# A change to a kernel

A Trainium2 kernel in Tile. Each change is traced through the code before it is run; then its result is given, and at the end why.

## The inputs

From the reference program:

~~~python
D_MODEL = 1024
BATCH = 1
SEQ = 256
DEPTH = 2
BLOCK = 128
NORM_EPS = 1e-6
SWA_WINDOW = 128
SWA_HEADS = 4
SWA_KV_HEADS = 2
SWA_HEAD_DIM = 64
CONV_WIDTH = 256
CONV_K = 3
MLA_HEADS = 4
MLA_Q_RANK = 256
MLA_KV_RANK = 128
MLA_NOPE_DIM = 64
MLA_ROPE_DIM = 32
MLA_V_DIM = 64
ROPE_THETA = 10000.0
SB_HEADS = 4
SB_HEAD_DIM = 64
GROUP_WIDTH = 256
N_GROUPS = 4
D_MIX = GROUP_WIDTH * N_GROUPS
A_Q = SWA_HEADS * SWA_HEAD_DIM
A_KV = SWA_KV_HEADS * SWA_HEAD_DIM
SB_W = SB_HEADS * SB_HEAD_DIM
IN_SIZES = (A_Q, A_KV, A_KV,
            CONV_WIDTH, CONV_WIDTH, CONV_WIDTH,
            MLA_Q_RANK, MLA_KV_RANK, MLA_ROPE_DIM,
            SB_W, SB_W, SB_W,
            D_MIX)
D_IN = int(sum(IN_SIZES))
SPLIT_IDX = [int(v) for v in np.cumsum(IN_SIZES)[:-1]]
N_META = 16
DN_HEADS = 4
DN_DK = 128
DN_DV = 128
DN_KEY = DN_HEADS * DN_DK
DN_VAL = DN_HEADS * DN_DV
CONV_W = 4
CHUNK = 64
SA_HEADS = 8
SA_DH = 64
SA_W = SA_HEADS * SA_DH
IDX_HEADS = 8
IDX_DH = 64
K_MAX = 256
def setup_inputs(seed=0):
    out = dict(first_inputs(seed))
    for name, value in second_inputs(seed + 1).items():
        if name != "x":
            out[name + "_2"] = value
    return out
def setup_inputs(seed=0):
    import zlib
    import numpy as np
    out = dict(_drawn_inputs(seed))
    spreads = {}
    factors = {'attn_sinks': 2.828,
     'conv_b': 4.582,
     'mla_q_norm': 2.947,
     'dn_norm_g_2': 8.0,
     'b_grp_2': 8.0,
     'b_rtr_2': 7.144}
    for name, (base, spread) in spreads.items():
        noise = np.random.default_rng([zlib.crc32(name.encode()), seed]).standard_normal(out[name].shape)
        drawn = base * np.exp(spread * noise) if base else spread * noise
        out[name] = __import__('jax').numpy.asarray(drawn.astype(out[name].dtype))
    for name, factor in factors.items():
        out[name] = (out[name] * factor).astype(out[name].dtype)
    return out
~~~

## The kernel

This version passes the check below. Parts that the changes do not touch are left out, as marked.

~~~python
import numpy as np
import concourse.bass as bass
import concourse.tile as tile
from concourse import mybir
F = mybir.dt.float32
FR = mybir.dt.float32r
BF = mybir.dt.bfloat16
I32 = mybir.dt.int32
AF = mybir.ActivationFunctionType
OP = mybir.AluOpType
AX = mybir.AxisListType
PSUM = bass.MemoryType.PSUM
NEG = -1.0e30
D = 1024
TM1 = 256
CAP = 64
MAIN = 64
EPS = 1e-6
WARM0 = 20
ASIDE = ({0: (0,), 1: (), 2: ()}, {1: (), 2: ()})
EARLY = (0, 0), (0, 1)
RING2 = 12, 13
FIRSTW = 3
PIECE = 512
WARM3 = 16, 16
WARM2 = 24, 10, 10
WARM1 = 8
GORD = (1, 3, 2, 0)
SEQ = (1, "conv", 3, 2, 0)
PAIRS = [*range(0, 16), *range(32, 48), *range(16, 32), *range(48, 64)]
SWAP = [(i + 16) % 32 for i in range(32)]
def _consts():
# ... lines 33 to 43 left out
    same = (j // 64) == (i // 64)
# ... lines 45 to 61 left out
    c["i32"] = np.broadcast_to(np.arange(32), (128, 32))
    c["slot"] = np.where(np.arange(128)[:, None] % 64 >= MAIN, -7, 0) + (2 * np.arange(16)[None, :] + np.arange(128)[:, None] // 64) * 512 + np.arange(128)[:, None] % 64
    freq = 10000.0 ** (-np.arange(16, dtype=np.float32) / np.float32(16))
    c["freq"] = np.broadcast_to(freq.astype(np.float32), (128, 16))
    return {k: np.ascontiguousarray(np.asarray(v, np.float32)) for k, v in c.items()}
_C = _consts()
MASKS = ["lt", "causal_neg", "window_neg", "dn_a", "dn_l", "lev1", "lev2", "lev4", "lev8", "lev16", "lev32", "lev1t", "ident"]
FIRST = ["freq", "eps6", "one", "ident"]
# ... lines 70 to 73 left out
NFIRST = sum(_COFF[_k][1] for _k in FIRST)
CONST = np.concatenate([_C[_k] for _k in _COFF], 1)
CMASK = np.concatenate([_C[_k] for _k in MASKS], 1)
# ... lines 77 to 89 left out
TT = ((0, 16), (16, 144), (144, 272))
ALPHA = float((2.0 * 2) ** 0.25)
def _cols(w, idx):
    return w[:, idx].reshape(8, 128, len(idx)).transpose(1, 0, 2).reshape(128, -1)
# ... lines 94 to 148 left out
    order = ["iq", "dk", "dq", "dv", "dz", "sk", "sq", "sv"]
# ... lines 150 to 168 left out
    w13 = np.concatenate([f("w1"), f("w3")], 3)
# ... lines 170 to 172 left out
class K:
    def __init__(self, tc, ins, outs):
        self.tc, self.nc, self.ins, self.outs = tc, tc.nc, ins, outs
        self.flip = 0
        self.ring = 4
    def c(self, name):
        o, n = _COFF[name]
        return self.cst[:, o:o + n]
    def b(self, name):
        o = MASKS.index(name) * 128
        return self.mask[:, o:o + 128]
    def ps(self, tag="ps"):
        return self.pp.tile([128, 512], F, name=tag, tag=tag, bufs=4)
    def sb(self, pool):
        def make(shape, name, dt=F, tag=None, bufs=1):
            n = int(np.prod(shape[1:])) * (2 if dt == BF else 4) * bufs
            self.rec[tag or name] = max(n, self.rec.get(tag or name, 0))
            return pool.tile(shape, dt, name=name, tag=tag or name, bufs=bufs)
        self.rec = {}
        return make
    def evac(self, out, in_, eng=None):
        nc = self.nc
        if eng is None:
            self.flip ^= 1
            eng = "a" if self.flip else "v"
        if eng == "a":
            nc.scalar.copy(out, in_)
        else:
            nc.vector.tensor_copy(out, in_)
    def setup(self, ctx):
        nc, tc = self.nc, self.tc
        self.cp = ctx.enter_context(tc.tile_pool(name="const", bufs=1))
        self.wp = ctx.enter_context(tc.tile_pool(name="wring", bufs=1))
        self.rp = ctx.enter_context(tc.tile_pool(name="resid", bufs=1))
        x = [self.rp.tile([128, 1024], F, name=f"x{t}", tag=f"h{t + 1}") for t in range(2)]
        self.pp = ctx.enter_context(tc.tile_pool(name="psum", bufs=4, space=PSUM))
        self.cst = self.cp.tile([128, CONST.shape[1]], F, name="cst")
        self.pos_i = self.cp.tile([128, 2], I32, name="pos_i")
        self.vec1 = [self.cp.tile([128, V1N], F, name=f"vec1_{l}") for l in range(2)]
        self.vec2 = [self.cp.tile([128, V2N], F, name=f"vec2_{l}") for l in range(2)]
# ... lines 213 to 218 left out
        self.h0 = self.rp.tile([128, 1024], F, name="h0", tag="h0")
        self.junk = self.cp.tile([128, 512], BF, name="junk")
        self.ident = self.c("ident")
        self.mask = self.cp.tile([128, CMASK.shape[1]], BF, name="mask")
        self.identb, self.causb, self.windb = self.b("ident"), self.b("causal_neg"), self.b("window_neg")
        self.onesb = self.cp.tile([128, 128], BF, name="onesb")
        nc.vector.memset(self.onesb, 1.0)
        self.zerob = self.cp.tile([128, 128], BF, name="zerob")
        nc.vector.memset(self.zerob, 0.0)
        self.mhalf = self.cp.tile([128, 8], F, name="mhalf")
        nc.vector.memset(self.mhalf, -0.5)
        return x
    def warm(self, n):
        p = self.ps().rearrange("p (i c) -> p i c", i=4)
        for i in range(n):
            m = self.nc.tensor.matmul(p, self.zerob, self.zerob[:, None, :].to_broadcast([128, 4, 128]), start=True, stop=True)
            self.tc.keep_in_program_order(m)
    def late(self, raw):
        nc = self.nc
        nc.sync.dma_start(self.cst[:, NFIRST:], self.ins["cst"][:, NFIRST:])
        nc.sync.dma_start(self.vec1[1], self.ins["vec1"][1])
        nc.sync.dma_start(self.h0[:16], self.ins["meta"])
        for l in range(2):
            nc.sync.dma_start(self.vec2[l], self.ins["vec2"][l])
        nc.sync.dma_start(raw, self.ins["cmask"])
        nc.vector.tensor_copy(self.mask, raw)
    def wtile(self, src, cols, k=8):
        w = self.wp.tile([128, 2048], F, name="w", tag="w", bufs=self.ring)
        self.nc.sync.dma_start(w[:, :k * cols], src)
        return w[:, :k * cols].rearrange("p (k c) -> p k c", k=k)
    def wsplit(self, sb, src, cols, k=8, tags=None, aside=0):
        nc = self.nc
        n = k * cols
        w = self.wp.tile([128, 2048], F, name="w", tag="w", bufs=self.ring)
# ... lines 253 to 268 left out
    def act_set(self, name):
        return self.tc.keep_in_program_order(self.nc.scalar.preload_act_table_set(name)).ins
    def rsqrt(self, out, in_, scale, eps, mul=1.0):
        nc = self.nc
        nc.scalar.activation(out, in_, AF.Ln, bias=self.c(eps)[:in_.shape[0]], scale=scale)
        nc.scalar.activation(out, out, AF.Exp, scale=-0.5)
    def rope_tables1(self, tmp):
        nc = self.nc
        self.cs1 = self.cp.tile([128, 2, 2, 16], F, name="cs1")
# ... lines 278 to 300 left out
    def block1(self, x):
        with self.tc.tile_pool(name="act1", bufs=1, reuse_waits="tile") as ap:
# ... lines 303 to 320 left out
    def sums1(self, sb, x, t):
        ss = sb([128, 2], "ss", bufs=2)
        for hf in range(2):
            self.nc.scalar.activation(sb([128, 512], "junkx", BF, tag="bc"), x[t][:, hf * 512:(hf + 1) * 512], AF.Square,
                                      accum_out=ss[:, hf:hf + 1])
        return ss
    def rs1(self, sb, ss, n=128, eps=EPS):
        nc = self.nc
        b = sb([128, 1], "rsb", bufs=3)[:n]
        nc.vector.tensor_scalar(b, ss[:n, 0:1], 1.0 / D, eps, op0=OP.mult, op1=OP.add)
        rs = sb([128, 1], "rs", bufs=3)[:n]
        nc.scalar.activation(rs, ss[:n, 1:2], AF.Ln, bias=b, scale=1.0 / D)
        self.rooted = nc.scalar.activation(rs, rs, AF.Exp, scale=-0.5)
        return rs
    def scale1(self, sb, x, t, first=False):
# ... lines 336 to 363 left out
    def layer1(self, l, x, sb):
# ... lines 365 to 368 left out
        V = lambda k, i=0: vec[:, V1OFF[k] + i:V1OFF[k] + i + 1]
        hh, hl = self.hx
        units = ["av", 4, 0, 1, 2, 3, 5]
# ... lines 372 to 390 left out
        def fm(u, half, p=None):
            w = unit(u)
            p = self.ps("mm")[:, :256] if p is None else p
            c = slice(half * 128, half * 128 + 128)
            for j, (a, b) in enumerate(((w[0], hh), (w[0], hl), (w[1], hh))):
                for k in range(8):
                    nc.tensor.matmul(p, a[:, k, c], b[:, k], start=j == 0 and k == 0, stop=j == 2 and k == 7)
            return p
        def tm(u, t, n):
            w = unit(u)
            p = self.ps("mm")[:, :n]
            s = slice(t * 128, (t + 1) * 128)
            for j, (a, b) in enumerate(((hh, w[0]), (hl, w[0]), (hh, w[1]))):
                for k in range(8):
                    nc.tensor.matmul(p, a[:, k, s], b[:, k], start=j == 0 and k == 0, stop=j == 2 and k == 7)
            return p
# ... lines 407 to 450 left out
        def gate(g):
            p = self.ps("mm")
            for i in range(2):
                fm(9 + g, i, p[:, i * 256:(i + 1) * 256])
                if i:
                    self.silu(sg[:, 2 * g:2 * g + 2].rearrange("p i q -> p (i q)"), p, sb([128, 512], "ge"))
                yield
            here.add(("g", g))
# ... lines 459 to 475 left out
        yh, yl = sb([128, 8, 256], "yh", FR), sb([128, 8, 256], "yl", FR)
# ... lines 477 to 491 left out
        def wait(*names):
            while not all(n in here for n in names):
                yield
# ... lines 495 to 515 left out
        def softmax(t, ps, scale, sinks):
            P = (k4("P1") if t else k2("P0")).rearrange("p (h k) -> p h k", h=4)
# ... lines 518 to 566 left out
        def attend():
# ... lines 568 to 603 left out
            for i in range(2):
                H = slice(i, 4, 2)
# ... lines 606 to 642 left out
            for hp in range(2):
                H = slice(2 * hp, 2 * hp + 2)
# ... lines 645 to 672 left out
            def c_terms(h):
                r = slice(64 * (h % 2), 64 * (h % 2) + 64)
                return [(qn[r, h // 2], kn[r, h // 2]), (qr[r, h // 2], kr[r])]
# ... lines 676 to 695 left out
            def a_terms(h):
                r = slice(64 * (h // 2), 64 * (h // 2) + 64)
                return [(aq[r, h % 2], ak[r])]
# ... lines 699 to 706 left out
        def norms():
            for g in GORD:
                yield from wait(g, ("g", g))
                finish(g)
                yield
# ... lines 712 to 718 left out
        gm = self.wp.tile([128, 2048], F, name="gm", tag="w", bufs=self.ring) if l else None
        gpost = gm[:, :1024] if l else sb([128, 1024], "gpost")
        src = self.ins["npost"]
        nc.sync.dma_start(gpost, bass.AP(tensor=src.tensor, offset=src.offset + l * 1024, ap=[[0, 128], [1, 1024]]))
        mx = [k4("mxo0"), gm[:, 1024:] if l else k4("mxo1")]
        acc = {}
        def out(t, us, groups):
            for g in groups:
                for u in us:
# ... lines 728 to 733 left out
                    for j, (a, b) in enumerate(((yh, w[0]), (yl, w[0]), (yh, w[1]))):
                        for k in (2 * g, 2 * g + 1):
                            nc.tensor.matmul(o, a[:, k, s], b[:, k], start=u % 2 == 0 and (g, j, k) == (GORD[0], 0, 2 * g),
                                             stop=u % 2 == 1 and (g, j, k) == (GORD[-1], 2, 2 * g + 1))
        def sums(t, hf, ss):
            p = acc[t, hf]
            nc.scalar.activation(self.junk, p, AF.Square, accum_out=ss[:, hf:hf + 1])
            nc.vector.tensor_mul(mx[t][:, hf * 512:(hf + 1) * 512], p, gpost[:, hf * 512:(hf + 1) * 512])
        def add(t, ss):
            rs = self.rs1(small, ss)
            for hf in range(2):
                c = slice(hf * 512, (hf + 1) * 512)
                nc.vector.scalar_tensor_tensor(x[t][:, c], mx[t][:, c], rs, x[t][:, c], op0=OP.mult, op1=OP.add)
# ... lines 747 to 765 left out
        def post():
            sums(1, 0, ssq[1])
            add(1, ssq[1])
        return post
    def silu(self, out, p, e):
        nc = self.nc
        nc.scalar.activation(e, p, AF.Exp, scale=-1.0)
        nc.scalar.activation(e, e, AF.Ln, bias=self.c("one")[:e.shape[0]])
        nc.scalar.activation(e, e, AF.Exp, scale=-1.0)
        nc.vector.tensor_mul(out, e, p)
    def rpow(self, out, in_, scale, eps):
        nc = self.nc
        n = in_.shape[0]
        nc.gpsimd.tensor_scalar(out, in_, scale, eps, op0=OP.mult, op1=OP.add)
        nc.gpsimd.tensor_tensor(out, out, self.mhalf[:n, :in_.shape[1]], op=OP.pow)
    def rows(self, dst, l, name):
        src = self.ins["rows2"]
        off = src.offset + (l * 4 + ROWS2.index(name)) * 1024
        self.nc.scalar.dma_start(dst, bass.AP(tensor=src.tensor, offset=off, ap=[[0, 128], [512, 2], [1, 512]]))
        return [dst[:, 0], dst[:, 1]]
    def turned(self, h, tiles):
        res = {}
        for t in tiles:
            n = TT[t][1] - TT[t][0]
            for q in range(2):
                p = res[t, q] = self.ps()
                for c in range(4):
                    self.nc.tensor.transpose(p[:, c * 128:c * 128 + n], h[t][:n, (4 * q + c) * 128:(4 * q + c + 1) * 128],
                                             self.ident[:n, :n])
        return res
    def transposed(self, dst, h, tiles, lo=None, eng=None, got=None):
        nc = self.nc
        for (t, q), p in (got or self.turned(h, tiles)).items():
            a, b = TT[t]
            v = p.rearrange("p (c n) -> p c n", c=4)[:, :, :b - a]
            o = dst[:, 4 * q:4 * q + 4, a:b]
            if lo is None:
                self.evac(o, v, eng)
            else:
                nc.scalar.copy(o, v)
                nc.vector.tensor_sub(lo[:, 4 * q:4 * q + 4, a:b], v, o.bitcast(F))
    def spreads(self, u, s, n, between=None):
        nc = self.nc
        nm, q = s[:n, 2:3], s[:, 3:5]
        nc.vector.tensor_scalar(nm, s[:n, 0:1], s[:n, 1:2], -1.0 / D, op0=OP.add, op1=OP.mult)
        for hf in range(2):
            nc.scalar.activation(self.junk[:n], u[hf][:n], AF.Square, bias=nm, accum_out=q[:n, hf:hf + 1])
        if between:
            between(nm)
        return nm, self.rs1(self.small, q, n, 1e-5)
    def layernorm(self, items, g, b):
        nc = self.nc
        todo = []
        def scale(o, v, n, nm, aside):
            for hf in range(2):
                if hf not in aside:
                    nc.vector.scalar_tensor_tensor(o[hf], v[hf], nm, g[hf][:n], op0=OP.add, op1=OP.mult)
# ... lines 823 to 838 left out
    def block2(self, l, h):
        from contextlib import ExitStack
        last = l == 1
        with ExitStack() as ctx:
            ap = ctx.enter_context(self.tc.tile_pool(name=f"act2_{l}", bufs=1, reuse_waits="tile"))
            h1 = self.attn2(l, h, ap, last)
        with ExitStack() as ctx:
            ap = ctx.enter_context(self.tc.tile_pool(name=f"moe_{l}", bufs=1, reuse_waits="tile"))
            post = self.moe(l, h1, ap, last)
        post()
        return h1
    def attn2(self, l, h, ap, last):
        nc = self.nc
        sb = self.sb(ap)
        for tag, w, bufs in (("d2", 512, 16), ("d2m", 64, 10), ("s272", 275, 12), ("P", 432, 2), ("PT", 384, 2), ("sv", 1536, 1),
                             ("bias1", 136, 1), ("bias2", 136, 1), ("ki", 272, 1), ("misc", 272, 1), ("sml", 48, 1), ("ex", 36, 1),
                             ("m8", 8, 4), ("whi0", 2048, 1), ("wlo0", 2048, 1), ("hh", 2176, 1),
                             ("yh", 1088, 1), ("oh", 1088, 1), ("ol", 1088, 1), ("qi", 1088, 1), ("whi1", 2048, 1),
                             ("wlo1", 2048, 1), ("hl", 2176, 1), ("zo", 2176, 1), ("skq", 2176, 1), ("qkv", 3264, 1)):
            sb([128, w], tag, bufs=bufs)
        vec = self.vec2[l]
        V = lambda k, i=0, n=1: vec[:, V2OFF[k] + i:V2OFF[k] + i + n]
        self.lg = self.cp.tile([128, 3, 36], F, name="lg", tag="lg", bufs=1)
# ... lines 862 to 868 left out
        units = [("misc", 0)] + [(n, g) for n in ("dk", "dq", "dv", "dz", "iq", "sk", "sq", "sv") for g in range(2)]
# ... lines 870 to 885 left out
        def proj(p, name, i):
            w = unit(name, i // 2)
            c = slice((i % 2) * 128, (i % 2) * 128 + (80 if name == "misc" else 128))
            for j, (a, x) in enumerate(((w[0], hh), (w[0], hl), (w[1], hh))):
                for k in range(8):
                    nc.tensor.matmul(p, a[:, k, c], x[:, k], start=j == 0 and k == 0, stop=j == 2 and k == 7)
        def fm(name, i):
            p = self.ps("mm")[:, :272]
            proj(p, name, i)
            return p
# ... lines 896 to 932 left out
        def decays():
            p = self.ps()
            for i, m in enumerate(("tri_in", "blk", "top", "bot")):
                w = self.c(m) if i < 2 else self.c(m).to_broadcast([128, 128])
                if i < 2:
                    nc.tensor.matmul(p[:16, 4 * i:4 * i + 4], w[:16, :16], gg[:16, 0], start=True, stop=True)
                nc.tensor.matmul(p[:, 8 + 8 * i:16 + 8 * i], w, gg[:, 1:3].rearrange("p t h -> p (t h)"), start=True, stop=True)
            nc.vector.tensor_copy(gc[:16, 0].rearrange("p a h -> p (a h)"), p[:16, 0:8])
            nc.vector.tensor_copy(gc[:, 1:3], p[:, 8:24].rearrange("p (a t h) -> p t a h", a=2, t=2))
            nc.scalar.activation(egl, p[:, 24:40].rearrange("p (c t h) -> p t c h", c=2, t=2), AF.Exp)
# ... lines 943 to 947 left out
        def squares(i):
            c = (4, 5, 6, 7, 0, 1, 2, 3)[i]
            sq = s272("sqk")
            nc.scalar.activation(sq, qkv[:, c], AF.Square)
            for t, (a, b) in enumerate(TT):
                nc.tensor.matmul(pss[:b - a, t * 8 + c:t * 8 + c + 1], sq[:, a:b], self.c("one"), start=True, stop=True)
# ... lines 954 to 979 left out
        q0 = 16 if last else 0
        nq = 272 - q0
        def delta():
# ... lines 983 to 1003 left out
            def tile_(t):
# ... lines 1005 to 1016 left out
                E = l4("dE")
# ... lines 1018 to 1020 left out
                DA, DL = l4("DA"), l4("DL")
# ... lines 1022 to 1030 left out
                AT, LT = DA, DL
# ... lines 1032 to 1036 left out
                X, XT = l4("dX"), l4("dXT")
# ... lines 1038 to 1048 left out
                while s <= top:
# ... lines 1050 to 1052 left out
                    M = l4("dM")
                    nc.vector.tensor_mul(M[:n, :, :n], hv(pm, n)[:n], bc(f"lev{s}"))
                    yield
                    if s < top:
# ... lines 1057 to 1061 left out
                        X = X2
# ... lines 1063 to 1067 left out
                    XT = XT2
# ... lines 1069 to 1099 left out
            S = None
            for t, (a, b) in enumerate(TT):
# ... lines 1102 to 1107 left out
                for c in range(2 if t else 1):
# ... lines 1109 to 1118 left out
                    if not (t == 2 and c == 1):
# ... lines 1120 to 1129 left out
                        S = S2
# ... lines 1131 to 1148 left out
        yh = big("yh", "yh", FR)
        oh, ol = big("oh", "oh", FR), big("ol", "ol", FR)
        def select():
            rcos, rsin = self.c("rcos"), self.c("rsin")
            def rope(dst, p):
                raw = s272("raw")
                self.evac(raw, p, "a")
                t = s272("rt")
                nc.vector.stream_shuffle(t, raw, SWAP)
                nc.vector.tensor_mul(t, t, rsin)
                nc.gpsimd.tensor_mul(raw, raw, rcos)
                nc.vector.tensor_add(dst, raw, t)
# ... lines 1161 to 1230 left out
            OFF = {0: 416, 1: 0, 2: 144}
            Pm = {}
            def probs(hd):
                hp, r = hd // 2, slice(64 * (hd % 2), 64 * (hd % 2) + 64)
                P = sb([128, 432], "P", bufs=2)
# ... lines 1236 to 1256 left out
            P = probs(0)
            for hd in range(8):
# ... lines 1259 to 1268 left out
                if hd % 2:
# ... lines 1270 to 1273 left out
                    PM = s272("PM", 32)
                    self.evac(PM[:, q0:], pm[:32, q0:272])
                PT = sb([128, 384], "PT", bufs=2)
# ... lines 1277 to 1288 left out
                P = nxt
            self.yl = yl
        order = (1, 2) if last else (1, 2, 0)
        acc = {}
# ... lines 1293 to 1306 left out
        def early():
            for t in order:
                acc[0, t] = self.ps()
                yield from out(0, t, (0,))
# ... lines 1311 to 1327 left out
        yl = self.yl
# ... lines 1329 to 1333 left out
        def logits(t):
            a, b = TT[t]
            self.transposed(hT, h, [t], eng="a")
            yield
            p = self.ps()
            for k in range(8):
                nc.tensor.matmul(p[:b - a, :36], hT[:, k, a:b], wr[:, k], start=k == 0, stop=k == 7)
            nc.vector.tensor_add(self.lg[:b - a, t], p[:b - a, :36], V("brt", 0, 36)[:b - a])
            yield
        turn = {t: logits(t) for t in order}
        us = {t: sb([128, 6], "lnu_s", bufs=3) for t in order}
        for hf in range(2):
            for t in order:
                n = TT[t][1] - TT[t][0]
                if hf:
                    acc[hf, t] = self.ps("mm")
                for i, _ in enumerate(out(hf, t, (0, 1) if hf else (1,))):
                    if hf and t == order[-1] and i == 2:
                        next(turn[1])
                p = acc[hf, t]
                c = slice(hf * 512, (hf + 1) * 512)
                nc.vector.scalar_tensor_tensor(u[t][hf][:n], h[t][:n, c], ALPHA, p[:n], op0=OP.mult, op1=OP.add,
# ... lines 1356 to 1358 left out
        with self.tc.issue_after(self.rooted.ins), self.tc.issue_after(self.normed.ins):
            for t in order:
                for _ in turn[t]:
                    pass
        self.warm(WARM3[l])
        return h
    def moe(self, l, h, ap, last):
        nc = self.nc
        sb = self.sb(ap)
        tiles = (1, 2) if last else (0, 1, 2)
        T = len(tiles)
        q0 = 16 if last else 0
        nr = RING2[l]
        seq = [0]
        def wunit(src, cols, k):
            u = seq[0]
            seq[0] += 1
            u -= FIRSTW
            if u >= 0 and u % (nr + self.ring) < nr:
                w = sb([128, 2048], f"w2r{u % (nr + self.ring)}")
            else:
                w = self.wp.tile([128, 2048], F, name="w", tag="w", bufs=self.ring)
            self.tc.keep_in_program_order(nc.sync.dma_start(w, src))
            return w.rearrange("p (k c) -> p k c", k=k)
        for i in range(nr):
            sb([128, 2048], f"w2r{i}")
        lg = self.lg[:, 3 - T:]
        part = {}
        for t in tiles:
            if t:
                hi, lo = sb([128, 1024], f"hi{t}", FR), sb([128, 1024], f"lo{t}", FR)
                nc.scalar.copy(hi, h[t])
                nc.gpsimd.tensor_sub(lo, h[t], hi.bitcast(F))
                part[t] = (hi, lo)
            else:
                m = sb([48, 1024], "hi0", FR)
                nc.gpsimd.memset(m.bitcast(F), 0.0)
                nc.scalar.copy(m[:16], h[0][:16])
                nc.gpsimd.tensor_sub(m[32:48], h[0][:16], m[:16].bitcast(F))
                part[t] = (m,)
        iota = lambda n: self.c("i32")[:, None, :n].to_broadcast([128, T, n])
        S = lambda nm, n=None, dt=F: sb([128, T] + ([n] if n else []), nm, dt)
        wide = lambda x, n: x[:, :, None].to_broadcast([128, T, n])
        def first_max(x, n, m, at, hot):
            nc.vector.tensor_reduce(m, x, axis=AX.X, op=OP.max)
            c = S(f"rcand{n}", n)
            nc.vector.tensor_tensor(c, x, m[:, :, None].to_broadcast([128, T, n]), op=OP.is_equal)
            nc.vector.scalar_tensor_tensor(c, c, -64.0, iota(n), op0=OP.mult, op1=OP.add)
            nc.vector.tensor_reduce(at, c, axis=AX.X, op=OP.min)
            nc.vector.tensor_tensor(hot, c, at[:, :, None].to_broadcast([128, T, n]), op=OP.is_equal)
# ... lines 1409 to 1416 left out
        mk, at = S("rmk", 2), S("rat", 2)
# ... lines 1418 to 1438 left out
        nc.tensor.matmul(P4[:, T], ones, sel[:, T - 1], start=False, stop=False)
        if not last:
            nc.tensor.matmul(P4[:, 0], lt[:16], sel[:16, 0], start=False, stop=False)
            nc.tensor.matmul(P4[:, 1:4], ones[:16], sel[:16, 0:1].to_broadcast([16, 3, 32]), start=False, stop=False)
# ... lines 1443 to 1452 left out
        nc.vector.scalar_tensor_tensor(code, wide(ga, 2), 8.0, at, op0=OP.mult, op1=OP.add)
        nc.vector.tensor_scalar(code, code, 512.0, 64.0 * 9 * 512 - 1, op0=OP.mult, op1=OP.add)
        rk = S("rrk", 32)
        nc.vector.scalar_tensor_tensor(rk, P4[:, :T], 1.0, sel, op0=OP.add, op1=OP.mult)
        rkm = {t: rk[:, j] for j, t in enumerate(tiles)}
        if not last:
            r2 = sb([48, 32], "rrk2")
            nc.vector.tensor_copy(r2, rk[:48, 0])
            nc.vector.tensor_copy(r2[32:48], rk[:16, 0])
            rkm[0] = r2
        rows = {0: 48, 1: 128, 2: 128}
        order = [t for t in (1, 2, 0) if t in tiles]
        def onehot(g):
            OH = {}
            for t in order:
                n = rows[t]
                OH[t] = sb([n, 4, CAP], f"OH{t}", FR)
                nc.vector.tensor_tensor(OH[t], self.c("i64")[:n, None, :].to_broadcast([n, 4, CAP]),
                                        rkm[t][:n, 4 * g:4 * g + 4, None].to_broadcast([n, 4, CAP]), op=OP.is_equal)
            return OH
        OH0 = onehot(0)
        self.count(sb, P4[:, T])
        wk = sb([128, 2, T, 32], "rwork")
# ... lines 1476 to 1479 left out
        R = sb([128, 4, 272], "rowsR")
        def spread():
            for r in range(4):
                p = self.ps()
                for j, t in enumerate(tiles):
                    a, b = TT[t]
                    n = b - a
                    src = (code if r < 2 else gate)[:n, j, r % 2:r % 2 + 1]
                    nc.tensor.matmul(p[:, a:b], src.to_broadcast([n, 128]), self.ident[:n, :n], start=j == 0, stop=j == T - 1)
                self.evac(R[:, r, q0:], p[:, q0:272])
        acc = h
        pend = []
        fresh = [True]
        sums = {t: self.small([128, 6], "lns", bufs=3) for t in tiles}
        spread2 = {}
        halves = lambda x: [x[:, :512], x[:, 512:]]
        def flush(final=False):
            for t in order:
                a, b = TT[t]
                n = b - a
                for hf in range(2):
                    p = self.ps()
                    for j, (ot, ys) in enumerate(pend):
                        for m in range(2):
                            nc.tensor.matmul(p, ot[:, a:a + 128], ys[hf][m], start=j == 0 and m == 0,
                                             stop=j == len(pend) - 1 and m == 1)
                    c = slice(hf * 512, (hf + 1) * 512)
                    if fresh[0]:
                        nc.vector.scalar_tensor_tensor(acc[t][:n, c], h[t][:n, c], ALPHA, p[:n], op0=OP.mult, op1=OP.add)
                    else:
                        nc.vector.scalar_tensor_tensor(acc[t][:n, c], acc[t][:n, c], 1.0, p[:n], op0=OP.mult, op1=OP.add,
                                                       accum_out=sums[t][:n, hf:hf + 1])
                if final:
                    spread2[t] = self.spreads(halves(acc[t]), sums[t], n)
            fresh[0] = False
            pend.clear()
        def load13(i):
            return [[wunit(self.ins["w13"][l, 2 * i + s, :, q * 2048:(q + 1) * 2048], 512, 4) for q in range(2)]
                    for s in range(2)]
        def load2(i):
            return [wunit(self.ins["w2e"][l, 2 * i + s], 1024, 2) for s in range(2)]
        for g in range(8):
            OH = onehot(g) if g else OH0
            passes = [(x, OH[t]) for t in order for x in part[t]]
            xg = sb([128, 8, 4 * CAP], "xg")
            for k in range(0, 8, 2):
                p = self.ps()
                for kk in range(2):
                    for i, (x, o) in enumerate(passes):
                        nc.tensor.matmul(p[:, kk * 256:(kk + 1) * 256], x[:, (k + kk) * 128:(k + kk + 1) * 128],
                                         o.rearrange("p e c -> p (e c)"), start=i == 0, stop=i == len(passes) - 1)
                self.evac(xg[:, k:k + 2].rearrange("p k c -> p (k c)"), p)
            def first(pr, hook=None, at=4):
                i = 2 * g + pr
                w13 = load13(i)
                ph = self.ps("mm")
                for k in range(8):
                    if k == at and hook:
                        hook()
                    for s in range(2):
                        nc.tensor.matmul(ph[64 * s:64 * s + 64], xg[:, k, (2 * pr + s) * CAP:(2 * pr + s + 1) * CAP],
                                         w13[s][k // 4][:, k % 4], start=k == 0, stop=k == 7)
                ident = self.c("slot")[:, i:i + 1]
                ot = sb([128, 272], "ot", FR, bufs=2)
                o1 = sb([128, 272], "o1")
                gs = sb([128, 2], "gs", bufs=2)
                for k in range(2):
                    nc.vector.scalar_tensor_tensor(o1[:, q0:], R[:, k, q0:], ident, R[:, 2 + k, q0:], op0=OP.is_equal,
                                                   op1=OP.mult, accum_out=gs[:, k:k + 1])
                nc.vector.tensor_add(gs[:, 0:1], gs[:, 0:1], gs[:, 1:2])
                nc.vector.tensor_scalar(o1[:, q0:], R[:, 0, q0:], ident, None, op0=OP.is_equal)
                nc.vector.scalar_tensor_tensor(ot[:, q0:272], R[:, 1, q0:], ident, o1[:, q0:], op0=OP.is_equal, op1=OP.add)
                hid = sb([128, 256], "hid", bufs=2)
                nc.scalar.activation(hid, ph[:, :256], AF.Silu)
                nc.vector.scalar_tensor_tensor(hid, hid, gs[:, 0:1], ph[:, 256:], op0=OP.mult, op1=OP.mult)
                return ot, hid
            def turn(hid):
                p = self.ps()
                for f in range(2):
                    nc.tensor.transpose(p[:, f * 128:(f + 1) * 128], hid[:, f * 128:(f + 1) * 128], self.ident)
                hidT = sb([128, 2, 128], "hidT", bufs=2)
                self.evac(hidT.rearrange("p f c -> p (f c)"), p[:, :256], "a")
                return hidT
            def second(pr, ot, hidT, hook=None):
                w2 = load2(2 * g + pr)
                ys = []
                for hf in range(2):
                    if hf and hook:
                        hook()
                    p = self.ps("mm")
                    for f in range(2):
                        for s in range(2):
                            nc.tensor.matmul(p[64 * s:64 * s + 64], hidT[:, f, 64 * s:64 * s + 64],
                                             w2[s][:, f, hf * 512:(hf + 1) * 512], start=f == 0, stop=f == 1)
                    yh = sb([128, 512], "yh", FR, bufs=4)
                    yl = sb([128, 512], "yl", FR, bufs=4)
                    nc.scalar.copy(yh, p)
                    nc.vector.tensor_sub(yl, p, yh.bitcast(F))
                    ys.append((yh, yl))
                pend.append((ot, ys))
            turned = []
            o0, h0 = first(0, spread if g == 0 else None, 7)
            o1, h1 = first(1, lambda: turned.append(turn(h0)))
            second(0, o0, turned[0], lambda: turned.append(turn(h1)))
            if g == 7:
                flush()
            second(1, o1, turned[1])
            if g == 7:
                gb = self.wp.tile([128, 2, 1024], F, name="gb", tag="w", bufs=self.ring)
                src = self.ins["rows2"]
                for i in range(2):
                    off = src.offset + (l * 4 + 2 + i) * 1024
                    nc.sync.dma_start(gb[:, i], bass.AP(tensor=src.tensor, offset=off, ap=[[0, 128], [1, 1024]]))
            if g == 7:
                self.overflow(l, tiles, sb, rkm, rows, R, part, acc, q0, sums)
                nc.scalar.copy(sb([128, 1], "oid"), pend[-1][1][1][0][:, :1].bitcast(F))
                self.act_set("natural_log_exp_and_others")
            flush(g == 7)
        def post():
            self.layernorm([(acc[t], halves(acc[t]), sums[t], TT[t][1] - TT[t][0], spread2[t], ASIDE[l][t]) for t in order],
                           halves(gb[:, 0]), halves(gb[:, 1]))
        return post
    def count(self, sb, lengths):
        nc = self.nc
        mxc = sb([128, 1], "mxc")
        nc.vector.tensor_reduce(mxc, lengths, axis=AX.X, op=OP.max)
        self.rounds = (272 - MAIN + CAP - 1) // CAP
        cmp = sb([128, 5], "cmp")
        for r in range(self.rounds):
            nc.vector.tensor_scalar(cmp[:, r:r + 1], mxc, float(MAIN + CAP * r), None, op0=OP.is_gt)
        nr = sb([128, 1], "nr")
        nc.vector.tensor_reduce(nr, cmp[:, :self.rounds], axis=AX.X, op=OP.add)
        self.nri = sb([128, 1], "nri", I32)
        nc.vector.tensor_copy(self.nri, nr)
    def overflow(self, l, tiles, sb, rkm, rows, R, part, acc, q0, sums):
        nc, tc = self.nc, self.tc
        base = sb([128, 1], "obase")
        nc.vector.memset(base, float(MAIN - CAP))
        ef = sb([128, 1], "oef")
        nrv = nc.values_load(self.nri[0:1, 0:1], min_val=0, max_val=self.rounds,
                             skip_runtime_bounds_check_because="a sum of that many comparisons")
        with tc.For_i(0, nrv, 1):
            nc.vector.tensor_scalar(base, base, float(CAP), None, op0=OP.add)
            nc.vector.memset(ef, -1.0)
            with tc.For_i(0, 32, 1) as e:
                w13 = []
                for q in range(2):
                    w = self.wp.tile([128, 2048], F, name="w", tag="w", bufs=self.ring)
                    nc.sync.dma_start(w, self.ins["w13"][l, bass.ds(e, 1), :, q * 2048:(q + 1) * 2048].rearrange("o p c -> p (o c)"))
                    w13.append(w.rearrange("p (k c) -> p k c", k=4))
                nc.vector.tensor_scalar(ef, ef, 1.0, None, op0=OP.add)
                oe = sb([128, 32], "oe")
                nc.vector.tensor_scalar(oe, self.c("i32"), ef, None, op0=OP.is_equal)
                xg = sb([128, 8, CAP], "oxg", tag="xg")
                OH = {}
                for t in tiles:
                    n = rows[t]
                    re = sb([128, 1], "ore", bufs=2)
                    scr = sb([128, 32], "oscr", bufs=2)
                    nc.vector.scalar_tensor_tensor(scr[:n], rkm[t][:n], 1.0, oe[:n], op0=OP.mult, op1=OP.mult, accum_out=re[:n])
                    nc.vector.tensor_sub(re[:n], re[:n], base[:n])
                    OH[t] = sb([n, 4, CAP], f"OH{t}", FR)[:, 0]
                    nc.vector.tensor_scalar(OH[t], self.c("s64")[:n], re[:n], None, op0=OP.is_equal)
                passes = [(x, OH[t]) for t in tiles for x in part[t]]
                for k in range(8):
                    p = self.ps()
                    for i, (x, o) in enumerate(passes):
                        nc.tensor.matmul(p[:, :CAP], x[:, k * 128:(k + 1) * 128], o, start=i == 0, stop=i == len(passes) - 1)
                    self.evac(xg[:, k], p[:, :CAP])
                ident = sb([128, 1], "oid")
                nc.vector.scalar_tensor_tensor(ident, ef, 512.0, base, op0=OP.mult, op1=OP.add)
                nc.vector.tensor_add(ident, ident, self.c("col"))
                ot = sb([128, 272], "ot", FR, bufs=2)
                o1 = sb([128, 272], "o1")
                gs = sb([128, 2], "gs", bufs=2)
                for k in range(2):
                    nc.vector.scalar_tensor_tensor(o1[:64, q0:], R[:64, k, q0:], ident[:64], R[:64, 2 + k, q0:],
                                                   op0=OP.is_equal, op1=OP.mult, accum_out=gs[:64, k:k + 1])
                nc.vector.tensor_add(gs[:64, 0:1], gs[:64, 0:1], gs[:64, 1:2])
                nc.vector.tensor_scalar(o1[:64, q0:], R[:64, 0, q0:], ident[:64], None, op0=OP.is_equal)
                nc.vector.scalar_tensor_tensor(ot[:64, q0:272], R[:64, 1, q0:], ident[:64], o1[:64, q0:], op0=OP.is_equal,
                                               op1=OP.add)
                ph = self.ps("mm")
                for k in range(8):
                    nc.tensor.matmul(ph[:64], xg[:, k], w13[k // 4][:, k % 4], start=k == 0, stop=k == 7)
                hid = sb([128, 256], "hid", bufs=2)
                w = self.wp.tile([128, 2048], F, name="w", tag="w", bufs=self.ring)
                nc.sync.dma_start(w, self.ins["w2e"][l, bass.ds(e, 1)].rearrange("o p c -> p (o c)"))
                w2 = w.rearrange("p (k c) -> p k c", k=2)
                nc.scalar.activation(hid[:64], ph[:64, :256], AF.Silu)
                nc.vector.scalar_tensor_tensor(hid[:64], hid[:64], gs[:64, 0:1], ph[:64, 256:], op0=OP.mult, op1=OP.mult)
                p = self.ps()
                for f in range(2):
                    nc.tensor.transpose(p[:, f * 64:(f + 1) * 64], hid[:64, f * 128:(f + 1) * 128], self.ident[:64, :64])
                hidT = sb([128, 2, 128], "hidT", bufs=2)
                self.evac(hidT[:, :, :64], p[:, :128].rearrange("p (f c) -> p f c", f=2))
                for hf in range(2):
                    p = self.ps("mm")
                    for f in range(2):
                        nc.tensor.matmul(p[:64], hidT[:, f, :64], w2[:, f, hf * 512:(hf + 1) * 512], start=f == 0, stop=f == 1)
                    yh = sb([128, 512], "yh", FR, bufs=4)[:64]
                    yl = sb([128, 512], "yl", FR, bufs=4)[:64]
                    nc.scalar.copy(yh, p[:64])
                    nc.vector.tensor_sub(yl, p[:64], yh.bitcast(F))
                    for t in tiles:
                        a, b = TT[t]
                        n = b - a
                        c = slice(hf * 512, (hf + 1) * 512)
                        p2 = self.ps()
                        nc.tensor.matmul(p2, ot[:64, a:a + 128], yh, start=True, stop=False)
                        nc.tensor.matmul(p2, ot[:64, a:a + 128], yl, start=False, stop=True)
                        nc.vector.scalar_tensor_tensor(acc[t][:n, c], acc[t][:n, c], 1.0, p2[:n], op0=OP.mult, op1=OP.add,
                                                       accum_out=sums[t][:n, hf:hf + 1])
def program(tc, ins, out):
    from contextlib import ExitStack
    nc = tc.nc
    with ExitStack() as ctx:
        k = K(tc, ins, None)
        x = k.setup(ctx)
        x = k.block1(x)
        h = [k.h0, *x]
        for l in range(2):
            h = k.block2(l, h)
        for t in range(2):
            for c in (slice(0, 512), slice(512, 1024)):
                nc.sync.dma_start(out[t, :, c], h[t + 1][:, c])
def kernel(**inputs):
    import concourse.bacc as bacc
    from concourse.bass_utils import run_bass_kernel_spmd
    arrays = {**host1(inputs), **host2(inputs)}
    nc = bacc.Bacc("TRN2", target_bir_lowering=False, num_devices=1, dynamic_dma_scratch_size=1024)
    ins = {n: nc.dram_tensor(n, a.shape, mybir.dt.from_np(a.dtype), kind="ExternalInput").ap() for n, a in arrays.items()}
    out = nc.dram_tensor("out", (2, 128, D), F, kind="ExternalOutput").ap()
    with tile.TileContext(nc) as tc:
        program(tc, ins, out)
    r = run_bass_kernel_spmd(nc, [arrays], core_ids=[0])
    return r.results[0]["out"].reshape(1, 256, D)
~~~

## The check

Each version is built for the chip and then run in the instruction-level simulator with its race detector on. The run must end, and the outputs must be finite and agree with the reference within bounds. A version can fail by a data race, a semaphore race, a deadlock, NaN or inf, wrong values, a read of memory that it has not written, or a refusal by the build. The simulator fills memory that was never written with NaN and refuses most reads of bytes that still belong to an earlier tile. Tile gives a tile its slot at its first write; tiles of one tag take their slots in the order in which the code first writes them, while other ready work may be reordered; a deadlock over slots is found when the kernel is built.

## Change 1, to the kernel above

~~~diff
--- before.py
+++ after.py
@@ -19,8 +19,10 @@
 WARM0 = 20
 ASIDE = ({0: (0,), 1: (), 2: ()}, {1: (), 2: ()})
 EARLY = (0, 0), (0, 1)
-RING2 = 12, 13
+RING2 = 13, 14
 FIRSTW = 3
+EXTRA = 6, 7
+LATE = 12
 PIECE = 512
 WARM3 = 16, 16
 WARM2 = 24, 10, 10
@@ -1369,19 +1371,40 @@
         T = len(tiles)
         q0 = 16 if last else 0
         nr = RING2[l]
-        seq = [0]
-        def wunit(src, cols, k):
-            u = seq[0]
-            seq[0] += 1
-            u -= FIRSTW
-            if u >= 0 and u % (nr + self.ring) < nr:
-                w = sb([128, 2048], f"w2r{u % (nr + self.ring)}")
-            else:
-                w = self.wp.tile([128, 2048], F, name="w", tag="w", bufs=self.ring)
-            self.tc.keep_in_program_order(nc.sync.dma_start(w, src))
-            return w.rearrange("p (k c) -> p k c", k=k)
         for i in range(nr):
             sb([128, 2048], f"w2r{i}")
+        units = []
+        for i in range(16):
+            a = [(self.ins["w13"][l, 2 * i + s, :, q * 2048:(q + 1) * 2048], 4) for s in range(2) for q in range(2)]
+            b = [(self.ins["w2e"][l, 2 * i + s], 2) for s in range(2)]
+            units += [a] if i % 2 == 0 else [a, ahead, b] if i % 2 else []
+            ahead = b
+        units = [x for u in units for x in u]
+        got = {}
+        slot = {EXTRA[0]: "yh", EXTRA[1]: "yl"}
+        rest = [u for u in range(len(units)) if u not in slot]
+        for i, u in enumerate(rest):
+            i -= FIRSTW
+            slot[u] = f"w2r{i % (nr + self.ring)}" if i >= 0 and i % (nr + self.ring) < nr else None
+        queue = rest[:LATE] + list(EXTRA) + rest[LATE:]
+        seq = [0]
+        def wunits(n):
+            res = []
+            for u in range(seq[0], seq[0] + n):
+                while u not in got:
+                    v = queue.pop(0)
+                    src, k = units[v]
+                    if slot[v]:
+                        w = sb([128, 2048], slot[v])
+                    else:
+                        w = self.wp.tile([128, 2048], F, name="w", tag="w", bufs=self.ring)
+                    self.tc.keep_in_program_order(nc.sync.dma_start(w, src))
+                    got[v] = w.rearrange("p (k c) -> p k c", k=k)
+                res.append(got[u])
+            seq[0] += n
+            return res
+        for n in ("yh", "yl"):
+            sb([128, 2048], n)
         lg = self.lg[:, 3 - T:]
         part = {}
         for t in tiles:
@@ -1462,11 +1485,15 @@
             rkm[0] = r2
         rows = {0: 48, 1: 128, 2: 128}
         order = [t for t in (1, 2, 0) if t in tiles]
+        def ohs():
+            if last:
+                both = self.rp.tile([128, 2, 4, CAP], FR, name="OH", tag="h0")
+                return {t: both[:, t - 1] for t in tiles}
+            return {t: sb([rows[t], 4, CAP], f"OH{t}", FR) for t in order}
         def onehot(g):
-            OH = {}
+            OH = ohs()
             for t in order:
                 n = rows[t]
-                OH[t] = sb([n, 4, CAP], f"OH{t}", FR)
                 nc.vector.tensor_tensor(OH[t], self.c("i64")[:n, None, :].to_broadcast([n, 4, CAP]),
                                         rkm[t][:n, 4 * g:4 * g + 4, None].to_broadcast([n, 4, CAP]), op=OP.is_equal)
             return OH
@@ -1513,11 +1540,7 @@
                     spread2[t] = self.spreads(halves(acc[t]), sums[t], n)
             fresh[0] = False
             pend.clear()
-        def load13(i):
-            return [[wunit(self.ins["w13"][l, 2 * i + s, :, q * 2048:(q + 1) * 2048], 512, 4) for q in range(2)]
-                    for s in range(2)]
-        def load2(i):
-            return [wunit(self.ins["w2e"][l, 2 * i + s], 1024, 2) for s in range(2)]
+        ytiles = {}
         for g in range(8):
             OH = onehot(g) if g else OH0
             passes = [(x, OH[t]) for t in order for x in part[t]]
@@ -1531,7 +1554,8 @@
                 self.evac(xg[:, k:k + 2].rearrange("p k c -> p (k c)"), p)
             def first(pr, hook=None, at=4):
                 i = 2 * g + pr
-                w13 = load13(i)
+                w = wunits(4)
+                w13 = w[:2], w[2:]
                 ph = self.ps("mm")
                 for k in range(8):
                     if k == at and hook:
@@ -1561,8 +1585,10 @@
                 self.evac(hidT.rearrange("p f c -> p (f c)"), p[:, :256], "a")
                 return hidT
             def second(pr, ot, hidT, hook=None):
-                w2 = load2(2 * g + pr)
+                w2 = wunits(2)
                 ys = []
+                if pr == 0:
+                    ytiles[g] = sb([128, 4, 512], "yh", FR), sb([128, 4, 512], "yl", FR)
                 for hf in range(2):
                     if hf and hook:
                         hook()
@@ -1571,8 +1597,7 @@
                         for s in range(2):
                             nc.tensor.matmul(p[64 * s:64 * s + 64], hidT[:, f, 64 * s:64 * s + 64],
                                              w2[s][:, f, hf * 512:(hf + 1) * 512], start=f == 0, stop=f == 1)
-                    yh = sb([128, 512], "yh", FR, bufs=4)
-                    yl = sb([128, 512], "yl", FR, bufs=4)
+                    yh, yl = (y[:, 2 * pr + hf] for y in ytiles[g])
                     nc.scalar.copy(yh, p)
                     nc.vector.tensor_sub(yl, p, yh.bitcast(F))
                     ys.append((yh, yl))
@@ -1591,7 +1616,7 @@
                     off = src.offset + (l * 4 + 2 + i) * 1024
                     nc.sync.dma_start(gb[:, i], bass.AP(tensor=src.tensor, offset=off, ap=[[0, 128], [1, 1024]]))
             if g == 7:
-                self.overflow(l, tiles, sb, rkm, rows, R, part, acc, q0, sums)
+                self.overflow(l, tiles, sb, rkm, rows, R, part, acc, q0, sums, ohs)
                 nc.scalar.copy(sb([128, 1], "oid"), pend[-1][1][1][0][:, :1].bitcast(F))
                 self.act_set("natural_log_exp_and_others")
             flush(g == 7)
@@ -1611,7 +1636,7 @@
         nc.vector.tensor_reduce(nr, cmp[:, :self.rounds], axis=AX.X, op=OP.add)
         self.nri = sb([128, 1], "nri", I32)
         nc.vector.tensor_copy(self.nri, nr)
-    def overflow(self, l, tiles, sb, rkm, rows, R, part, acc, q0, sums):
+    def overflow(self, l, tiles, sb, rkm, rows, R, part, acc, q0, sums, ohs):
         nc, tc = self.nc, self.tc
         base = sb([128, 1], "obase")
         nc.vector.memset(base, float(MAIN - CAP))
@@ -1631,14 +1656,13 @@
                 oe = sb([128, 32], "oe")
                 nc.vector.tensor_scalar(oe, self.c("i32"), ef, None, op0=OP.is_equal)
                 xg = sb([128, 8, CAP], "oxg", tag="xg")
-                OH = {}
+                OH = {t: o[:, 0] for t, o in ohs().items()}
                 for t in tiles:
                     n = rows[t]
                     re = sb([128, 1], "ore", bufs=2)
                     scr = sb([128, 32], "oscr", bufs=2)
                     nc.vector.scalar_tensor_tensor(scr[:n], rkm[t][:n], 1.0, oe[:n], op0=OP.mult, op1=OP.mult, accum_out=re[:n])
                     nc.vector.tensor_sub(re[:n], re[:n], base[:n])
-                    OH[t] = sb([n, 4, CAP], f"OH{t}", FR)[:, 0]
                     nc.vector.tensor_scalar(OH[t], self.c("s64")[:n], re[:n], None, op0=OP.is_equal)
                 passes = [(x, OH[t]) for t in tiles for x in part[t]]
                 for k in range(8):
@@ -1671,14 +1695,14 @@
                 p = self.ps()
                 for f in range(2):
                     nc.tensor.transpose(p[:, f * 64:(f + 1) * 64], hid[:64, f * 128:(f + 1) * 128], self.ident[:64, :64])
+                ys = sb([128, 4, 512], "yh", FR), sb([128, 4, 512], "yl", FR)
                 hidT = sb([128, 2, 128], "hidT", bufs=2)
                 self.evac(hidT[:, :, :64], p[:, :128].rearrange("p (f c) -> p f c", f=2))
                 for hf in range(2):
                     p = self.ps("mm")
                     for f in range(2):
                         nc.tensor.matmul(p[:64], hidT[:, f, :64], w2[:, f, hf * 512:(hf + 1) * 512], start=f == 0, stop=f == 1)
-                    yh = sb([128, 512], "yh", FR, bufs=4)[:64]
-                    yl = sb([128, 512], "yl", FR, bufs=4)[:64]
+                    yh, yl = (y[:64, hf] for y in ys)
                     nc.scalar.copy(yh, p[:64])
                     nc.vector.tensor_sub(yl, p[:64], yh.bitcast(F))
                     for t in tiles:
~~~

### Trace

1. The diff, hunk by hunk.
- Constants: `RING2` becomes 13, 14; `EXTRA = 6, 7` and `LATE = 12` are new.
- `moe` head: `wunit` gives way to `units`, `slot`, `queue`, `wunits`; tags `w2r*`, `w`, and units 6 and 7 in tags `yh` and `yl`, which get [128, 2048] reservations.
- `ohs()`: when `last`, one [128, 2, 4, 64] tile in `self.rp`, tag `h0`; otherwise the old `OH{t}` tags.
- `load13` and `load2` go; `ytiles` appears.
- `first` takes `wunits(4)`, `second` takes `wunits(2)` and, at `pr == 0`, allocates `yh`/`yl` as [128, 4, 512] with the default `bufs=1`, sliced by `2 * pr + hf`.
- The call to `overflow` passes `ohs`; inside it `OH` comes from `ohs()`, and `yh`/`yl` come from a new pair [128, 4, 512] of the same tags, indexed `y[:64, hf]`.

2. Does `units` match the order of use? For i=0 it adds a0, four entries. For i=1 it adds a1, b0, b1, so 4+2+2. Per group the sequence is a0, a1, b0, b1, 12 entries, 96 in all. The calls are `first(0)` 4, `first(1)` 4, `second(0)` 2, `second(1)` 2. Unit 12 is a2's first entry, used by group 1. `ahead` is not evaluated at i=0, so no unbound name. `w[:2], w[2:]` gives w13[s][k // 4] with q inside s, the order in which `a` was built. These agree.

3. The queue by hand. `rest[:12]` is 0..5, 8..13, and then come 6, 7, 14, and so on. The first `wunits(4)` pops 0..3: units 0, 1, 2 into `w`, unit 3 into `w2r0`. The second needs 4..7: it pops 4, 5 (`w2r1`, `w2r2`), 8..13 (`w2r3`..`w2r8`), 6 (`yh`), 7 (`yl`). None of these reuses a slot of a moe unit. Unit 14 then takes `w2r9`. With ring 4 and nr 13, rest index 16 (unit 18) is the first to return to `w`; its predecessors there are units 0..2 and earlier tiles, which are consumed earlier. Middle trip: rest index 20 is i=17, giving `w2r0`, whose earlier tile is unit 3, read in `first(0)` of group 0, long before. From unit 14 on, load order equals use order, so no load waits on a reader that waits on that same load. At g=7 the final `wunits(2)` asks for units 94 and 95 and the queue ends. The loads themselves make no cycle.

4. Is `OH` in tag `h0` sound? In the last layer `tiles` is (1, 2), so `part`, `acc`, `order` and the final output `h[t + 1]` leave `h[0]` alone within `moe`. `h0` has 4096 bytes per partition and the new tile 2*4*64*4 = 2048. Its two halves are each written by the `is_equal` instruction before the xg matmuls read them. In `overflow`, `o[:, 0]` is written for both tiles before `passes` reads it. The next `onehot` waits on xg matmuls already earlier in the code. No unwritten byte is read.

5. Space. Each layer gains one 8 KiB `w2r` slot; the last layer sheds two 1 KiB `OH` slots. `yh` and `yl` were 4 x 2 KiB each and remain 8 KiB each. The widths of `CONST`, `vec1`, `vec2` and the `small` pool are in lines left out, so the total cannot be formed.

6. Units 6 and 7 in `yh`/`yl`: who reads them, and does the next `yh` tile come later? Unit 6 is (i=1, s=1, q=0), read by the matmuls of `first(1)` at g=0. `ytiles[0]` is first written by `nc.scalar.copy(yh, p)` in `second(0)`, after those matmuls. No cycle there.

7. Group to group: `ytiles[1]` needs `ytiles[0]` released. Its last readers are the matmuls in `flush` at the end of g=0 (`for m in range(2)` over `ys[hf][m]`), which are issued before `second(0)` of g=1. The single slot costs overlap but makes no cycle for g = 0 to 6.

8. The last group is different: what is still live in `yh` when `overflow` runs? At g=7 `second(0)` fills indices 0 and 1 of `ytiles[7]`, `flush()` reads them and clears `pend`, `second(1)` fills indices 2 and 3 of the same tile and appends them to `pend`. Then come `self.overflow(...)`, the `oid` copy from `pend[-1][1][1][0]`, and only then `flush(g == 7)`, which reads indices 2 and 3. So `ytiles[7]` is not released until after the overflow loop.

9. Inside the loop, `ys = sb([128, 4, 512], "yh", FR), sb([128, 4, 512], "yl", FR)` is a new tile of the one-slot tag. Its first write is `nc.scalar.copy(yh, p[:64])`. It needs the slot that `ytiles[7]` holds, and that tile's last readers stand behind the loop. In the old version `bufs=4` held four separate [128, 512] tiles: the early `flush()` released the two of `second(0)`, and the overflow's two tiles took those slots while the two pending ones stayed. The merged tile has no half that can be released.

10. Could the final flush matmuls be scheduled before the loop and free the tile? Their `self.ps()` tiles have tag `ps`, and the loop also takes `ps` tiles, written in code before them; tiles of one tag are first written in code order. The `ps` tiles of the flush therefore cannot be written ahead of those in the loop. The loop body reaches its `yh` write before it can end. The cycle is closed: the loop's `yh` waits for `ytiles[7]` to be released, the release waits for the final `flush`, and the flush waits for the loop. `yl` has the same cycle.

11. Does the runtime count `nrv` possibly being 0 avoid it? Slots are assigned while the kernel is built, and the loop body is always traced, so the trip count does not matter. `ot` with `bufs=2` escapes because o0 is released by the early flush and o1 keeps the other slot.

12. Weighing: the load order, the `h0` reuse and the indices hold. An overrun of SBUF cannot be ruled out from the printed lines, but nothing shows one. The slot cycle of step 10 is certain on every schedule and arises already in layer 0. The forecast is a deadlock over the `yh`/`yl` slots, found at the build.

Verdict before the run: it deadlocks (chance of passing: 5 in 100).

### Result

The version deadlocked.

~~~text
DeadlockException: Deadlock detected!
Tile yh_8214 (needed by I-8078, BassTileLoopBlock from kernel.py::1646) is waiting for a slot of tag 'yh' (without tag= or offset=, a tile's tag is its name) of pool 'moe_0' (bufs=1); all of that tag's slots are held by yh_8002.
If the tiles on a line above must be live at the same time, raise bufs= for their tag or give some of them another tag.
  line 1737, in kernel: with tile.TileContext(nc) as tc:
~~~

## Trying a fix

Steps 8 to 10 already found it: in `moe_0`, `yh_8214` inside the loop needs the one slot (bufs=1) that `yh_8002`, which is `ytiles[7]`, holds until the final `flush`. The repair lends the loop that pair's spent halves, indices 0 and 1; `yl` alike.

~~~diff
--- before.py
+++ after.py
@@ -1617,5 +1617,5 @@
                     nc.sync.dma_start(gb[:, i], bass.AP(tensor=src.tensor, offset=off, ap=[[0, 128], [1, 1024]]))
             if g == 7:
-                self.overflow(l, tiles, sb, rkm, rows, R, part, acc, q0, sums, ohs)
+                self.overflow(l, tiles, sb, rkm, rows, R, part, acc, q0, sums, ohs, ytiles[g])
                 nc.scalar.copy(sb([128, 1], "oid"), pend[-1][1][1][0][:, :1].bitcast(F))
                 self.act_set("natural_log_exp_and_others")
@@ -1637,5 +1637,5 @@
         self.nri = sb([128, 1], "nri", I32)
         nc.vector.tensor_copy(self.nri, nr)
-    def overflow(self, l, tiles, sb, rkm, rows, R, part, acc, q0, sums, ohs):
+    def overflow(self, l, tiles, sb, rkm, rows, R, part, acc, q0, sums, ohs, ys):
         nc, tc = self.nc, self.tc
         base = sb([128, 1], "obase")
@@ -1696,5 +1696,4 @@
                 for f in range(2):
                     nc.tensor.transpose(p[:, f * 64:(f + 1) * 64], hid[:64, f * 128:(f + 1) * 128], self.ident[:64, :64])
-                ys = sb([128, 4, 512], "yh", FR), sb([128, 4, 512], "yl", FR)
                 hidT = sb([128, 2, 128], "hidT", bufs=2)
                 self.evac(hidT[:, :, :64], p[:, :128].rearrange("p (f c) -> p f c", f=2))
~~~

The loop no longer asks for a new `yh` or `yl` tile, so no slot wait remains there. It writes indices 0 and 1, whose readers in the early `flush()` precede it; the final `flush` and the `oid` copy read only 2 and 3. No space is added. The remaining risk lies in faults that the deadlock hid, such as one in the reuse of `h0` in the last layer. None shows in the printed lines. Chance of passing: 79 in 100.

The patched version passed the check.

The run confirms that lending indices 0 and 1 of `ytiles[7]` to the loop removes the deadlock, and that nothing it hid fails the check; the patched version was not run on a chip. The patch cures the fault. It keeps the groups' merged tiles, the load order and the reuse of `h0`; only the loop's own pair is gone. Loop writes wait for the early `flush()`, as its writes into the freed slots did before the change. No hunk was tested alone.

## Why change 1 failed

The rule that decides the case comes from the message: a new tile of a tag whose slots are all held waits until one of them is released. A tile is released only after all its reads and writes, so a merged tile is held by its last pending part.

Before the change four [128, 512] slots each for `yh` and `yl` protected these lines: the early `flush()` released the two of `second(0)`, which the loop's two tiles could take.

On a chip. The build stops while the instructions are being ordered, so no program exists and nothing reaches a chip.

The trace in hindsight. Steps 8 to 10 decided it and hold. The message confirms the wait for the `yh` slot; the rest of that cycle, and the same cycle for `yl`, follow from the code and were not reported.

Step 5 rested on left-out widths; the patched version, with the same reservations, passed, so space is settled.

To carry over. When several small tiles of a tag are merged into a larger tile with fewer slots, check whether a new tile of that tag needs a slot while some part of an old one is still to be used by code that cannot run before the new tile's first write. No part is released before the whole.
